# A change to a kernel

A Trainium2 kernel in raw Bass. Each change is traced through the code before it is run; then its result is given, and at the end why.

## The inputs

From the reference program:

~~~python
D_MODEL = 1024
BATCH = 1
SEQ = 512
DEPTH = 1
CHUNK = 64
N_META = 16
Q_BLOCK = 128
HEAD_DIM = 64
H_SB = 8
H_DIFF = 4
D_SB = H_SB * HEAD_DIM
D_DIFF = H_DIFF * 2 * HEAD_DIM
D_MIX = D_SB + D_DIFF
D_IN = 3 * D_SB + 3 * D_DIFF
N_BUCKETS = 32
MAX_DISTANCE = 128
N_EXPERTS = 32
TOP_K = 4
D_FF = D_MODEL
SWIGLU_ALPHA = 1.702
SWIGLU_LIMIT = 7.0
EXPERT_BLOCK = 128
NORM_EPS = 1e-6
SUBLN_EPS = 1e-5
NEG_BIG = -1e30
kernel_name = "hymba_stickbreak_diffattn_gptoss_moe"
_drawn_inputs = setup_inputs
def setup_inputs(seed: int = 0) -> dict:
    key = jax.random.key(seed)
    ks = jax.random.split(key, 20)
    f32 = jnp.float32
    nrm = lambda k, shape, s: jax.random.normal(k, shape, f32) * s
    return {
        "x": nrm(ks[0], (BATCH, SEQ, D_MODEL), 1.0),
        "meta_tokens": nrm(ks[1], (N_META, D_MODEL), 1.0),
        "rel_bias": nrm(ks[2], (N_BUCKETS, H_DIFF), 0.3),
        "attn_norm": 1.0 + nrm(ks[3], (DEPTH, D_MODEL), 0.02),
        "w_in": nrm(ks[4], (DEPTH, D_MODEL, D_IN), D_MODEL ** -0.5),
        "w_out": nrm(ks[5], (DEPTH, D_MIX, D_MODEL), D_MIX ** -0.5),
        "lambda_q1": nrm(ks[6], (DEPTH, HEAD_DIM), 0.1),
        "lambda_k1": nrm(ks[7], (DEPTH, HEAD_DIM), 0.1),
        "lambda_q2": nrm(ks[8], (DEPTH, HEAD_DIM), 0.1),
        "lambda_k2": nrm(ks[9], (DEPTH, HEAD_DIM), 0.1),
        "subln_gain": 1.0 + nrm(ks[10], (DEPTH, 2 * HEAD_DIM), 0.02),
        "ffn_norm": 1.0 + nrm(ks[11], (DEPTH, D_MODEL), 0.02),
        "w_router": nrm(ks[12], (DEPTH, D_MODEL, N_EXPERTS), D_MODEL ** -0.5),
        "b_router": nrm(ks[13], (DEPTH, N_EXPERTS), 0.01),
        "w1": nrm(ks[14], (DEPTH, N_EXPERTS, D_MODEL, 2 * D_FF), D_MODEL ** -0.5),
        "b1": nrm(ks[15], (DEPTH, N_EXPERTS, 2 * D_FF), 0.01),
        "w2": nrm(ks[16], (DEPTH, N_EXPERTS, D_FF, D_MODEL), D_FF ** -0.5),
        "b2": nrm(ks[17], (DEPTH, N_EXPERTS, D_MODEL), 0.01),
        "final_norm": 1.0 + nrm(ks[18], (D_MODEL,), 0.02),
    }
def setup_inputs(seed=0):
    import zlib
    import numpy as np
    out = dict(_drawn_inputs(seed))
    spreads = {}
    factors = {'lambda_k2': 4.229, 'b1': 8.0, 'b2': 8.0, 'final_norm': 2.905}
    for name, (base, spread) in spreads.items():
        noise = np.random.default_rng([zlib.crc32(name.encode()), seed]).standard_normal(out[name].shape)
        drawn = base * np.exp(spread * noise) if base else spread * noise
        out[name] = __import__('jax').numpy.asarray(drawn.astype(out[name].dtype))
    for name, factor in factors.items():
        out[name] = (out[name] * factor).astype(out[name].dtype)
    return out
~~~

## The kernel

This version passes the check below. Parts that the changes do not touch are left out, as marked.

~~~python
import numpy as np
import concourse.bass as bass
from concourse import mybir
from contextlib import ExitStack
F32 = mybir.dt.float32
BF16 = mybir.dt.bfloat16
I32 = mybir.dt.int32
U32 = mybir.dt.uint32
ACT = mybir.ActivationFunctionType
ALU = mybir.AluOpType
AX = mybir.AxisListType
P = 128
D = 1024
KT = D // P
T = 512
TT = T // P
META = 16
NKEY = META + T
HD = 64
HS, HF = 8, 4
NE, TOPK = 32, 4
SLOTS = 32
Q = P // SLOTS
QD = D // Q
THR = T // SLOTS
AHEAD = 64
MAXBLK = (T * TOPK + NE * (SLOTS - 1)) // SLOTS
NG = MAXBLK + 7
CH = 8192
# ... lines 30 to 40 left out
C_ID, C_SLOT, C_EXP, C_D, C_B, C_R, C_CM, C_CA = 0, 128, 160, 161, 162, 163, 164, 165
NCA = 166
# ... lines 43 to 89 left out
        self.eng, self.sem, self.n = eng, sem, 0
# ... lines 91 to 94 left out
def build(nc, I, out):
    ctx = ExitStack()
    with ctx:
        def sb(name, shape, dt=F32):
            return ctx.enter_context(nc.sbuf_tensor("sb_" + name, shape, dt))
        def sem(name):
            return ctx.enter_context(nc.semaphore(name))
# ... lines 102 to 106 left out
        arena = sb("arena", [P, 6 * CH])
# ... lines 108 to 132 left out
        ssd, rinvd, nxd, nyd = (dif[:, ofs + i * HF * TT:ofs + (i + 1) * HF * TT] for i in range(4))
        ofs += 4 * HF * TT
        losc = dif[:, ofs:ofs + 2 * HF * META]
        ofs += 2 * HF * META
# ... lines 137 to 143 stand in the diff
        qs = arena[:, o:o + 4 * T].rearrange("p (f q) -> p f q", f=4)
        o += 4 * T
        qd = arena[:, o:o + 4 * T].rearrange("p (f q) -> p f q", f=4)
        o += 4 * T
        zmask = [arena[:, o + i * ZW:o + (i + 1) * ZW] for i in range(2)]
# ... lines 149 to 184 left out
        work = sb("work", [P, 5 * 512])
        def turned(o):
            return work[:, o:o + QD].rearrange("p (k s) -> p k s", k=KT)
        xg = [work[:, 0:QD], work[:, QD:2 * QD]]
        xT = turned(2 * QD)
# ... lines 190 to 195 stand in the diff
        o += 4 * HD
        identb = work[:, o:o + P // 2].bitcast(BF16)
        o += P // 2
        assert o >= 3 * QD
        ct = work[:, o:o + NCT]
# ... lines 201 to 214 left out
        prow = hot[0:1, 288:288 + NG]
# ... lines 216 to 224 left out
        ca = sb("ca", [P, NCA])
        ident = ca[:, C_ID:C_ID + P]
        ball = sb("ball", [P, 3 * D], BF16)
        g6 = sb("g6", [P, TT, NE, 6], BF16)
        osq = sb("osq", [P, P])[:, :]
        acol = sb("acol", [P, KT])
# ... lines 231 to 237 stand in the diff
        sidx = sb("sidx", [P, NG], I32)
        etab = sb("etab", [1, NG], I32)
        btabi = sb("btabi", [1, NE], I32)
        ptab = sb("ptab", [1, NG - 2], I32)
        order = sb("order", [1, NE], I32)
        gidx = sb("gidx", [P, 2], I32)
        sidc = sb("sidc", [P, 2], I32)
        c6 = sb("c6", [P, 9])
        sm = sb("sm", [P, 50])
        ss, rs, rinv = sm[:, 0:5], sm[:, 5:13], sm[:, 13:18]
        gcol, nlam, lsum = sm[:, 22:23], sm[:, 23:24], sm[:, 24:26]
        nm, nx, ny, eps6, eps5 = sm[:, 29:33], sm[:, 33:34], sm[:, 34:35], sm[:, 35:36], sm[:, 38:39]
        ones1 = sm[:, 39:40]
        nx5, ny5 = sm[:, 40:45], sm[:, 45:50]
        PS = ctx.enter_context(nc.psum_tensor("PS", [P, 8, 512], F32))
        PF = PS[:, :, :].rearrange("p b n -> p (b n)")
        ca_in, cb_in, gain_in, meta_in = sem("ca_in"), sem("cb_in"), sem("gain_in"), sem("meta_in")
        x_in = [sem(f"x_in{t}") for t in range(TT)]
# ... lines 256 to 262 left out
        rinv_ready, eps_ready = sem("rinv_ready"), sem("eps_ready")
# ... lines 264 to 277 left out
        op_done, h_ready, hsq_done, xf_ready = sem("op_done"), sem("h_ready"), sem("hsq_done"), sem("xf_ready")
        xf_out = [sem(f"xf_out{t}") for t in range(TT)]
        spare_out, h_out, xfT_done, xfT_ready = sem("spare_out"), sem("h_out"), sem("xfT_done"), sem("xfT_ready")
        lg_done, e4_in, e4_ready, msk_ready = sem("lg_done"), sem("e4_in"), sem("e4_ready"), sem("msk_ready")
# ... lines 282 to 286 left out
        added = sem("added")
        lg_read, root_ready, scaled = sem("lg_read"), sem("root_ready"), sem("scaled")
        wr_ready, g6_ready = sem("wr_ready"), sem("g6_ready")
        xf_last, late_step, late_gates, rt_ready = sem("xf_last"), sem("late_step"), sem("late_gates"), sem("rt_ready")
        w1_full = [[sem(f"w1_full{par}{c}") for c in range(4)] for par in range(2)]
        w2_full = [[sem(f"w2_full{par}{c}") for c in range(2)] for par in range(2)]
        slots_ready, list_done, list_step, list_ready = (sem("slots_ready"), sem("list_done"),
                                                         sem("list_step"), sem("list_ready"))
        xg_in = [sem("xg_in0"), sem("xg_in1")]
        xT_ready, sel_ready = sem("xT_ready"), sem("sel_ready")
        up_done, y_done = sem("up_done"), sem("y_done")
        w1_read, w2_read = sem("w1_read"), sem("w2_read")
        gat_ready, sig_ready, hid_step, act_ready = sem("gat_ready"), sem("sig_ready"), sem("hid_step"), sem("act_ready")
# ... lines 300 to 305 stand in the diff
        EARLY = 8
        banks = [(2 * (u % 4), 2 * (u % 4) + 1) if g == 1 else (2 * (u % 4),)
                 for u, (g, _) in enumerate(units[:EARLY])]
        banks += [(3,), (4,), (5,), (3,), (4,)]
# ... lines 310 to 325 left out
        def w2v(e, c):
            return I["w2"][e, 2 * c * QD:2 * (c + 1) * QD, :].rearrange("(p j) n -> p j n", j=4)
        def w2d(par, c):
            return w2t(par)[:, 4 * c:4 * c + 4, :]
# ... lines 330 to 334 left out
        def _(sp):
            sp.dma_start(mx, I["meta_tokens"]).then_inc(meta_in, 16)
# ... lines 337 to 355 left out
            sp.dma_start(acc[T:T + SLOTS, :], zmask[0][0:SLOTS, 0:D]).then_inc(spare_out, 16)
            sp.dma_start(xfd[Q * T:Q * T + P, :], zmask[0][:, 0:QD]).then_inc(spare_out, 16)
# ... lines 358 to 360 left out
            def w1_load(e, c):
                sp.dma_start(w1t(e)[:, 2 * c:2 * c + 2, :], w1v(e, c)).then_inc(w1_full[e][c], 16)
# ... lines 363 to 367 left out
            for t in range(TT):
                sp.dma_start(res[:, t, :], I["x"][t * P:(t + 1) * P, :]).then_inc(x_in[t], 16)
# ... lines 370 to 373 left out
            sp.dma_start(wr, I["w_router"].rearrange("(k p) e -> p k e", p=P)).then_inc(rout_in, 16)
            sp.dma_start(br, I["b_router"].to_broadcast([P, NE])).then_inc(rout_in, 16)
            sp.dma_start(fcol, I["ffn_cols"]).then_inc(rout_in, 16)
            sp.wait_ge(o_done, HF * TT)
            sp.dma_start(gain, I["ffn_row"].to_broadcast([P, D])).then_inc(gain_in, 16)
            sp.wait_ge(oT_done, HF)
            for c in range(2, 4):
                w1_load(0, c)
            sp.wait_ge(half_kept, 2 * TT)
            sp.wait_ge(sc_done, 2 * HF * TT)
# ... lines 384 to 392 stand in the diff
                if t == TT - 2:
                    sp.wait_ge(op_done, 2 * TT - 1)
                    sp.dma_start(w2d(0, 0), w2v(0, 0)).then_inc(w2_full[0][0], 16)
# ... lines 396 to 413 stand in the diff
                    e = sp.value_load(order[0:1, bass.ds(2 * i + par, 1)], min_val=0, max_val=NE - 1)
                    last = sp.value_load(btabi[0:1, bass.ds(2 * i + (par - 2), 1)], min_val=1, max_val=MAXBLK)
                    for c in range(4):
                        sp.wait_ge(w1_read, 4 * last + c)
                        sp.dma_start(w1t(par)[:, 2 * c:2 * c + 2, :],
                                     I["w1"][bass.ds(e, 1), c * QD:(c + 1) * QD, :]
                                     .rearrange("e (p j) n -> p (e j) n", j=2)).then_inc(w1_full[par][c], 16)
                    for c in range(2):
                        sp.wait_ge(w2_read if c == 0 else y_done, last)
# ... lines 423 to 436 stand in the diff
        def _(pool):
            step = Steps(pool, pool_step)
            pool.dma_start(cstage, I["cb"]).then_inc(cb_in, 16)
            zero = Steps(pool, zeros_ready)
            zero(nc.gpsimd.memset(arena[:, 3 * CH + 8 * T:3 * CH + 8 * T + 2 * ZW], 0.0))
# ... lines 442 to 459 left out
            nc.gpsimd.memset(ones1, 1.0).then_inc(ball_ready, 1)
            pool.wait_ge(ball_ready, 1)
            for t in range(TT):
                nc.gpsimd.tensor_copy(g6[:, t, :, 3:6], cb[:, B_TOK + 3 * t:B_TOK + 3 * t + 3].unsqueeze(1)
                                      .to_broadcast([P, NE, 3])).then_inc(g6_ready, 1)
# ... lines 465 to 480 left out
            for t in range(2, TT):
# ... lines 482 to 490 left out
                nc.gpsimd.tensor_tensor(part[2], row, part[1], ALU.subtract).then_inc(late_gates, 1)
            def gather(n, b):
                if not (isinstance(n, int) and n == 0):
                    pool.wait_ge(gather_turn, n)
                pool.wait_ge(list_ready, n + 1)
                nc.gpsimd.tensor_tensor(sm[:, 36:37], ones1, ones1, ALU.mult).then_inc(gather_turn, 1)
                pool.indirect_dma_start(out=xg[b], out_offset=None, in_=xfd, in_offset=bass.IndirectOffsetOnAxis(
# ... lines 498 to 536 stand in the diff
            def rsqrt(src, y, n, eps):
                rows = slice(0, src.shape[0])
                step(nc.scalar.activation(y, src, ACT.Ln, scale=1.0 / n, bias=eps[rows]))
                act.activation(y, y, ACT.Exp, scale=-0.5).then_inc(rinv_ready, 1)
            act.preload_act_table_set("natural_log_exp_and_others")
            act.dma_start(ca[:, :], I["ca"]).then_inc(ca_in, 16)
            act.dma_start(ct, I["ct"]).then_inc(ca_in, 16)
            act.dma_start(hot, I["hot"]).then_inc(hot_in, 16)
            act.dma_start(rs[0:NE, 0:HF], I["rel_bias"]).then_inc(hot_in, 16)
            srcs = [mx] + [h[:, t, :] for t in range(TT)]
            act.wait_ge(eps_ready, 3)
            for i in range(5):
                rows = META if i == 0 else P
                act.wait_ge(meta_in if i == 0 else x_in[i - 1], 16)
# ... lines 551 to 553 left out
                act.activation(vreg[0:rows, part * D:(part + 1) * D], srcs[i], ACT.Square,
                               accum_out=ss[0:rows, i:i + 1]).then_inc(ss_done, 1)
# ... lines 556 to 558 left out
            for i in range(5):
                rows = META if i == 0 else P
                act.activation(turnd[0:rows, i, 0:rows], ident[0:rows, 0:rows], ACT.Copy,
                               scale=rinv[0:rows, i:i + 1]).then_inc(diag_ready, 1)
            act.wait_ge(rrow_done, 1)
            act.activation(rrow[:, META:NKEY], PS[:, 1, :], ACT.Copy).then_inc(rrow_ready, 1)
            act.activation(rrow[:, 0:META], PS[:, 3, 0:META], ACT.Copy).then_inc(rrow_ready, 1)
# ... lines 566 to 635 left out
            def diff_squares(i):
# ... lines 637 to 639 left out
                act.activation(osq, oall[:, i, :], ACT.Square,
                               accum_out=ssd[:, i:i + 1]).then_inc(osq_done, 1)
# ... lines 642 to 664 left out
            def token_copy(t):
                act.wait_ge(xfT_done, 2 * t + 2)
                if t >= 2:
                    act.wait_ge(lg_done, t - 1)
                act.activation(stT[t % 2].rearrange("p (b k) n -> p b k n", b=2),
                               PS[:, 4:6, :].rearrange("p b (k n) -> p b k n", k=4),
                               ACT.Copy).then_inc(xfT_ready, 1)
            def choice_exp(t):
                act.wait_ge(e4_in, t + 1)
                if t >= 2:
                    step(act.activation(e4, v8[:, t, 0:TOPK], ACT.Exp, bias=ntop[:, t:t + 1],
                                        accum_out=tot[:, t:t + 1]))
# ... lines 677 to 687 left out
            choice_exp(1)
            choice_exp(2)
            token_root(3)
            choice_exp(3)
# ... lines 692 to 720 stand in the diff
            nc.vector.memset(eps6, 1e-6).then_inc(eps_ready, 1)
            nc.vector.memset(eps5, 1e-5).then_inc(eps_ready, 1)
            nc.vector.memset(ss, 1.0).then_inc(eps_ready, 1)
            nc.vector.memset(sm[:, 26:27], 1.0).then_inc(w1_read, 3)
            def rsqrt(src, y, n, eps, ready, count):
                rows = slice(0, src.shape[0])
                dve.wait_ge(ready, count)
                step(nc.vector.tensor_scalar(nx[rows], src, 1.0 / n, eps, ALU.mult, ALU.add))
                step(nc.vector.tensor_scalar(ny[rows], y, y, nx[rows], ALU.mult, ALU.mult))
                step(nc.vector.tensor_scalar(ny[rows], ny[rows], -0.5, 1.5, ALU.mult, ALU.add))
                step(nc.vector.tensor_tensor(y, y, ny[rows], ALU.mult))
            def rsqrt_units(src, y, nx, ny, n, eps, ready, count):
                dve.wait_ge(ready, count)
                step(nc.vector.tensor_scalar(nx, src, 1.0 / n, eps, ALU.mult, ALU.add))
                step(nc.vector.tensor_tensor(ny, y, y, ALU.mult))
                step(nc.vector.tensor_tensor(ny, ny, nx, ALU.mult))
                step(nc.vector.tensor_scalar(ny, ny, -0.5, 1.5, ALU.mult, ALU.add))
                step(nc.vector.tensor_tensor(y, y, ny, ALU.mult))
# ... lines 739 to 749 left out
            for n, i in enumerate((1, 2, 3, 4, 0)):
                dve.wait_ge(tr_done, n + 1)
                s = 2 * (i % 4) if i else 2
                rows, c0 = (P, META + (i - 1) * P) if i else (META, 0)
# ... lines 754 to 986 left out
            step(nc.vector.scalar_tensor_tensor(junk, PS[0:NE, 7, 0:NE], code, onesf, ALU.is_lt, ALU.mult,
                                                accum_out=rank))
            step(nc.vector.scalar_tensor_tensor(junk, ie0, rank, ct[0:NE, T_PL:T_PL + NE], ALU.is_equal, ALU.mult,
                                                accum_out=place))
# ... lines 991 to 999 left out
            def slot_list(n):
                e = dve.value_load(etab[0:1, n:n + 1] if isinstance(n, int) else etab[0:1, bass.ds(n, 1)],
                                   min_val=0, max_val=NE - 1)
                dve.wait_ge(list_done, n)
                slot_places(e, b64[:, bass.ds(n, 1)])
            def slot_rows(n, b, r):
                if not (isinstance(r, int) and r == 0):
                    dve.wait_ge(xg_in[b], r * 16)
                dve.wait_ge(list_done, n + 1)
                nc.vector.tensor_copy(c6[:, 0:6], PS[:, 5, 0:6]).then_inc(list_step, 1)
                dve.wait_ge(list_step, 5 * n + 1)
                nc.vector.tensor_scalar(c6[:, 6:7], c6[:, 4:5], float(P), c6[:, 3:4], ALU.mult, ALU.add)\
                    .then_inc(list_step, 1)
                nc.vector.tensor_scalar(c6[:, 7:8], c6[:, 5:6], ca[:, C_D:C_D + 1], ca[:, C_B:C_B + 1],
                                        ALU.mult, ALU.add).then_inc(list_step, 1)
                nc.vector.tensor_scalar(c6[:, 8:9], c6[:, 5:6], ca[:, C_R:C_R + 1], ca[:, C_R:C_R + 1],
                                        ALU.mult, ALU.subtract).then_inc(list_step, 1)
                nc.vector.tensor_scalar(gates[:, bass.ds(n, 1)], c6[:, 0:1], c6[:, 1:2], c6[:, 2:3],
                                        ALU.add, ALU.add).then_inc(list_step, 1)
                dve.wait_ge(list_step, 5 * n + 5)
                nc.vector.tensor_scalar(gidx[:, b:b + 1], c6[:, 6:7], float(Q), c6[:, 7:8], ALU.mult, ALU.add)\
# ... lines 1021 to 1026 stand in the diff
            dve.wait_ge(g6_ready, TT)
            dve.wait_ge(late_gates, 2)
            slot_places(0, 0.0)
            step(nc.vector.tensor_scalar(at, ie0, place, None, ALU.is_equal))
            dve.wait_ge(places_done, 1)
# ... lines 1032 to 1039 left out
            step(nc.vector.tensor_copy(ee[:, 1:2], ends[:, 0:1]))
            nc.vector.tensor_tensor(cin, cin, cmp, ALU.subtract).then_inc(cmp_ready, 1)
            dve.wait_ge(tab_done, 1)
            step(nc.vector.tensor_copy(egf[:, :], PS[:, 5, 256:256 + NG]))
            step(nc.vector.tensor_copy(etab[:, :], egf[0:1, :]))
# ... lines 1045 to 1051 stand in the diff
            nc.vector.memset(nx, 0.0).then_inc(tab_ready, 1)
# ... lines 1053 to 1063 stand in the diff
            def hidden(n, b, r):
# ... lines 1065 to 1072 stand in the diff
                nc.vector.scalar_tensor_tensor(gat[b], lin, 1.0, gat[b], ALU.add, ALU.mult).then_inc(act_ready, 1)
# ... lines 1074 to 1125 stand in the diff
            pe.wait_ge(consts_ready, 2)
            pe.wait_ge(hot_in, 32)
            for b in range(2):
                mm(PS[0:HF, b, 0:328], rs[0:NE, 0:HF], hot[:, b * 328:(b + 1) * 328],
                   start=True, stop=True).then_inc(brow_mm, 1)
            for i in (1, 2, 3, 4, 0):
                rows = META if i == 0 else P
                pe.wait_ge(meta_in if i == 0 else x_in[i - 1], 16)
# ... lines 1134 to 1426 left out
            mm(PS[0:NE, 7, 0:NE], onesf, keyd, start=True, stop=True).then_inc(codes_done, 1)
            pe.wait_ge(place_ready, 1)
            mm(PS[0:NE, 7, 0:NE], onesf, keyd, start=True, stop=True).then_inc(places_done, 1)
            def slot_product(n):
                pe.wait_ge(slots_ready, n * 5 + 5)
                for t in range(TT):
                    last = mm(PS[:, 5, 0:6], slots[:, t, :], g6c[:, t, :], start=t == 0, stop=t == TT - 1)
                last.then_inc(list_done, 1)
            slot_product(0)
            pe.wait_ge(nb_ready, 1)
            mm(PS[0:NE, 7, 0:2], later, nb2, start=True, stop=True).then_inc(bs_done, 1)
# ... lines 1438 to 1441 left out
            mm(PS[0:1, 4, 0:NE], ee[:, 1:2], at, start=True, stop=True)
            mm(PS[0:1, 4, NE:2 * NE], ee[:, 0:1], at, start=True, stop=True).then_inc(tab_done, 1)
            def places_of(n):
                both = pe.value_load(ptab[0:1, n:n + 1] if isinstance(n, int) else ptab[0:1, bass.ds(n, 1)],
                                     min_val=0, max_val=AHEAD * NE + NE)
# ... lines 1447 to 1453 stand in the diff
                        pe.wait_ge(w1_full[par][k // 2], (at_place // 2) * 16 + 16)
                    for c in range(Q):
                        last = mm(PS[group(c), b, :].rearrange("p (a n) -> p a n", a=4),
# ... lines 1457 to 1516 stand in the diff
    a, ct, b, hot = shape_constants()
    arrays = {}
    for name, value in inputs.items():
        value = np.ascontiguousarray(value)
        if name in ("x", "w_in", "w_out", "w_router", "w1", "b1", "w2", "b2"):
            value = value[0]
        if name == "final_norm":
            value = value[None]
        arrays["in_" + name] = value
    arrays["in_attn_cols"] = np.ascontiguousarray(arrays["in_attn_norm"].reshape(KT, P).T)
# ... lines 1527 to 1532 stand in the diff
    out = nc.dram_tensor("out", (T, D), F32, kind="ExternalOutput").ap()
    build(nc, aps, out)
    r = run_bass_kernel_spmd(nc, [arrays], core_ids=[0])
    return r.results[0]["out"].reshape(1, T, D)
~~~

## The check

Each version is built for the chip and then run in the instruction-level simulator with its race detector on. The run must end, and the outputs must be finite and agree with the reference within bounds. A version can fail by a data race, a semaphore race, a deadlock, NaN or inf, wrong values, a read of memory that it has not written, or a refusal by the build. The simulator fills memory that was never written with NaN and refuses most reads of bytes that still belong to an earlier tile.

## Change 1, to the kernel above

~~~diff
--- before.py
+++ after.py
@@ -137,7 +137,10 @@
         assert ofs <= CH
         fgain = arena[:, 0:D]
         fh = arena[:, D:5 * D].rearrange("p (t d) -> p t d", t=TT)
-        fsq = arena[:, 5 * D:9 * D].rearrange("p (t d) -> p t d", t=TT)
+        fsq = arena[:, 5 * D:6 * D]
+        tokens = arena[0:2 * SLOTS, 6 * D:6 * D + T]
+        onehot = arena[0:2 * SLOTS, 6 * D + T:6 * D + 2 * T]
+        lastrow = arena[0:2 * SLOTS, 6 * D + 2 * T:6 * D + 2 * T + 1]
         fg = arena[:, 9 * D:13 * D].rearrange("p (t d) -> p t d", t=TT)
         wo = slot(2)
         o = 3 * CH
@@ -190,6 +193,7 @@
         gat = [work[:, 3 * QD:4 * QD], work[:, 4 * QD:5 * QD]]
         actT = turned(5 * QD)
         yb = [work[b * SLOTS:(b + 1) * SLOTS, 6 * QD:10 * QD] for b in range(2)]
+        yboth = work[0:2 * SLOTS, 6 * QD:10 * QD]
         brow = work[0:HF, 0:NREL]
         o = NREL
         lamv = work[:, o:o + 4 * HD].rearrange("p (a d) -> p a d", a=4)
@@ -231,7 +235,7 @@
         g6c = sb("g6c", [P, TT, 6], BF16)
         rk = sb("rk", [P, TT, NE])
         slots = sb("slots", [P, TT, P], BF16)
-        selb = sb("selb", [P, 2, SLOTS], BF16)
+        selb = sb("selb", [P, 3, SLOTS], BF16)
         egf = sb("egf", [P, NG])
         b64 = sb("b64", [P, NG])
         gates = sb("gates", [P, NG])
@@ -300,6 +304,8 @@
         actT_ready, y_ready, y_out = sem("actT_ready"), sem("y_ready"), sem("y_out")
         acc_in, fin_sq, fin_ready, out_out = sem("acc_in"), sem("fin_sq"), sem("fin_ready"), sem("out_out")
         fin_gain, fin_root, fin_odd = sem("fin_gain"), sem("fin_root"), sem("fin_odd")
+        row_done, hot_ready, back_done, fin_sum = sem("row_done"), sem("hot_ready"), sem("back_done"), sem("fin_sum")
+        y_high, sel2_ready = sem("y_high"), sem("sel2_ready")
         units = [(g, i) for g in range(3) for i in range(5 if g == 2 else 4)]
         units += [(g, i) for i in range(4) for g in (3, 4, 5)] + [(5, 4)]
         is_v = [g in (2, 5) and f < 4 for g, f in units]
@@ -384,9 +390,6 @@
             w1_load(1, 0)
             w1_load(1, 2)
             for t in range(TT):
-                if t == TT - 1:
-                    sp.wait_ge(op_done, 2 * TT)
-                    w1_load(1, 3)
                 sp.wait_ge(h_ready, 2 * (t + 1))
                 sp.dma_start(acc[t * P:(t + 1) * P, :],
                              res[:, t, :]).then_inc(h_out, 16)
@@ -396,18 +399,17 @@
                 if t < TT - 1:
                     sp.wait_ge(xf_ready, t + 1)
                 else:
+                    sp.wait_ge(op_done, 2 * TT)
+                    w1_load(1, 3)
                     sp.wait_ge(xf_last, Q)
                 sp.dma_start(token_tile(xfd, t),
                              stage[t % 2]).then_inc(xf_out[t], 16)
+            sp.wait_ge(xg_in[0], 16)
             sp.dma_start(w2d(0, 1), w2v(0, 1)).then_inc(w2_full[0][1], 16)
             sp.wait_ge(h_out, 16 * TT)
             w1_load(1, 1)
-            for t in range(TT):
-                sp.wait_ge(xf_out[t], 16)
-            sp.wait_ge(lg_done, TT)
-            sp.dma_start(w2d(1, 0), w2v(1, 0)).then_inc(w2_full[1][0], 16)
-            sp.wait_ge(late_gates, 2)
-            sp.dma_start(w2d(1, 1), w2v(1, 1)).then_inc(w2_full[1][1], 16)
+            for c in range(2):
+                sp.dma_start(w2d(1, c), w2v(1, c)).then_inc(w2_full[1][c], 16)
             sp.wait_ge(tab_ready, 1)
             with sp.Fori(1, NE // 2) as i:
                 for par in range(2):
@@ -423,14 +425,16 @@
                         sp.dma_start(w2d(par, c),
                                      I["w2"][bass.ds(e, 1), 2 * c * QD:2 * (c + 1) * QD, :]
                                      .rearrange("e (p j) n -> p (e j) n", j=4)).then_inc(w2_full[par][c], 16)
-            nb = sp.value_load(btabi[0:1, NE - 1:NE], min_val=1, max_val=MAXBLK)
-            sp.wait_ge(up_done, nb)
+            nb = sp.value_load(btabi[0:1, NE - 1:NE], min_val=TOPK * T // SLOTS, max_val=MAXBLK)
+            ended = sp.value_load(btabi[0:1, NE - 2:NE - 1], min_val=1, max_val=MAXBLK)
+            sp.wait_ge(w1_read, 4 * ended + 3)
+            sp.dma_start(tokens, I["tokens"].to_broadcast([2 * SLOTS, T])).then_inc(acc_in, 16)
             sp.dma_start(fgain, I["final_norm"].to_broadcast([P, D])).then_inc(acc_in, 16)
-            sp.wait_ge(y_out, nb * 16)
+            sp.wait_ge(added, nb)
             for t in range(TT):
                 sp.dma_start(fh[:, t, :], acc[t * P:(t + 1) * P, :]).then_inc(x_in[t], 16)
             for t in range(TT):
-                sp.wait_ge(fin_odd if t % 2 else fin_ready, t // 2 + 1)
+                sp.wait_ge(*((fin_ready, 1), (fin_ready, 2), (fin_odd, 1), (fin_ready, 3))[t])
                 sp.dma_start(out[t * P:(t + 1) * P, :], fg[:, t, :]).then_inc(out_out, 16)
             sp.wait_ge(out_out, 16 * TT)
         @block.gpsimd
@@ -498,39 +502,54 @@
                     ap=gidx[:, b:b + 1], axis=0)).then_inc(xg_in[b], 16)
             def scatter(n, b):
                 pool.wait_ge(scatter_turn, n + 1)
-                pool.wait_ge(y_ready, 5 * n + 5)
+                pool.wait_ge(y_ready, 3 * n + 3)
+                pool.wait_ge(y_high, 2 * n + 2)
                 nc.gpsimd.tensor_tensor(sm[:, 37:38], ones1, ones1, ALU.mult).then_inc(scatter_turn, 1)
                 pool.indirect_dma_start(out=acc, out_offset=bass.IndirectOffsetOnAxis(
                     ap=sidc[0:SLOTS, b:b + 1], axis=0), in_=yb[b], in_offset=None,
                     compute_op=ALU.add).then_inc(y_out, 16)
+            def landed(n):
+                pool.wait_ge(added, n + 2)
+                pool.wait_ge(y_out, n * 16 + 16)
+                nc.gpsimd.tensor_tensor(sm[:, 21:22], ones1, ones1, ALU.mult).then_inc(added, 1)
             pool.wait_ge(spare_out, 32)
             for t in range(TT):
                 pool.wait_ge(xf_out[t], 16)
             gather(0, 0)
             gather(1, 1)
             pool.wait_ge(tab_ready, 1)
-            nb = pool.value_load(btabi[0:1, NE - 1:NE], min_val=1, max_val=MAXBLK)
-            for n in (2, 3, 4):
-                pool.wait_ge(xT_ready, n - 1)
-                gather(n, n % 2)
+            nb = pool.value_load(btabi[0:1, NE - 1:NE], min_val=TOPK * T // SLOTS, max_val=MAXBLK)
             pool.wait_ge(h_out, 16 * TT)
             nc.gpsimd.tensor_tensor(sm[:, 37:38], ones1, ones1, ALU.mult).then_inc(scatter_turn, 1)
             nc.gpsimd.tensor_tensor(sm[:, 21:22], ones1, ones1, ALU.mult).then_inc(added, 2)
+            for n in (2, 3):
+                pool.wait_ge(xT_ready, n - 1)
+                gather(n, n % 2)
             scatter(0, 0)
-            with pool.Fori(0, MAXBLK // 2) as i:
-                for b in range(2):
-                    g = 2 * i + (1 + b)
-                    with pool.If(g < nb):
-                        pool.wait_ge(xT_ready, g + 3)
-                        gather(g + 4, 1 - b)
-                        pool.wait_ge(added, g + 1)
-                        pool.wait_ge(y_out, g * 16)
-                        nc.gpsimd.tensor_tensor(sm[:, 21:22], ones1, ones1, ALU.mult).then_inc(added, 1)
-                        scatter(g, 1 - b)
+            pool.wait_ge(xT_ready, 3)
+            gather(4, 0)
+            landed(0)
+            scatter(1, 1)
+            landed(1)
+            def pass_on(g, b):
+                pool.wait_ge(xT_ready, g + 2)
+                gather(g + 3, 1 - b)
+                scatter(g, b)
+                landed(g)
+            with pool.Fori(1, MAXBLK // 2) as i:
+                g = 2 * i
+                with pool.If(g + 2 < nb):
+                    pass_on(g, 0)
+                    with pool.If(g + 3 < nb):
+                        pass_on(g + 1, 1)
                     pool.nop()
-            pool.wait_ge(xg_in[0], (nb + 5) // 2 * 16)
-            pool.wait_ge(xg_in[1], (nb + 4) // 2 * 16)
-            pool.wait_ge(y_out, nb * 16)
+                pool.nop()
+            pool.wait_ge(acc_in, 32)
+            for t in (0, 2):
+                pool.wait_ge(fin_sum, t + 1)
+                nc.gpsimd.tensor_tensor(fg[:, t, :], fh[:, t, :], fgain, ALU.mult).then_inc(fin_gain, 1)
+            pool.wait_ge(xg_in[0], (nb + 2) // 2 * 16)
+            pool.wait_ge(xg_in[1], (nb + 1) // 2 * 16)
         @block.scalar
         def _(act):
             step = Steps(act, act_step)
@@ -692,29 +711,53 @@
             def sigmoid(n, b):
                 act.wait_ge(gat_ready, n + 1)
                 act.activation(PS[:, 2 + b, 0:QD], gat[b], ACT.Sigmoid, scale=HID_ALPHA).then_inc(sig_ready, 1)
+            def high_outputs(n, b):
+                act.wait_ge(y_done, n + 1)
+                act.wait_ge(added, n + 1)
+                for c in (2, 3):
+                    rows = slice(c * SLOTS, (c + 1) * SLOTS)
+                    act.activation(yb[b][:, c * QD:(c + 1) * QD], PS[rows, 4 + 2 * b, 0:QD], ACT.Copy,
+                                   scale=gates[rows, bass.ds(n, 1)]).then_inc(y_high, 1)
+            def final_norm():
+                act.preload_act_table_set("natural_log_exp_and_others")
+                n0 = step.n
+                for t in range(TT):
+                    act.wait_ge(fin_sum, t + 1)
+                    if t >= 1:
+                        act.wait_ge(fin_sq, t)
+                    act.activation(fsq, fh[:, t, :], ACT.Square, accum_out=ss[:, t:t + 1]).then_inc(fin_sq, 1)
+                    act.wait_ge(fin_sq, t + 1)
+                    if t % 2 == 1:
+                        u = t - 1
+                        rsqrt(ss[:, u:u + 2], rinv[:, u:u + 2], D, eps6)
+                act.wait_ge(fin_root, 2)
+                act.wait_ge(fin_gain, 2)
+                act.activation(fg[:, 2, :], fg[:, 2, :], ACT.Copy, scale=rinv[:, 2:3]).then_inc(fin_odd, 1)
+                step.n = n0
             act.wait_ge(tab_ready, 1)
-            nb = act.value_load(btabi[0:1, NE - 1:NE], min_val=1, max_val=MAXBLK)
+            nb = act.value_load(btabi[0:1, NE - 1:NE], min_val=TOPK * T // SLOTS, max_val=MAXBLK)
             sigmoid(0, 0)
-            with act.Fori(0, (MAXBLK + 1) // 2) as i:
-                for b in range(2):
-                    g = 2 * i + b
-                    with act.If(g < nb):
-                        act.preload_act_table(ACT.Sigmoid)
-                        with act.If(g + 1 < nb):
-                            sigmoid(g + 1, 1 - b)
-                        act.nop()
+            sigmoid(1, 1)
+            sigmoid(2, 0)
+            high_outputs(0, 0)
+            high_outputs(1, 1)
+            def act_block(g, b):
+                act.preload_act_table(ACT.Sigmoid)
+                with act.If(g + 1 < nb):
+                    sigmoid(g + 1, 1 - b)
+                    high_outputs(g, b)
+                with act.Else():
+                    high_outputs(g, b)
+                    final_norm()
+                act.nop()
+            with act.Fori(1, (MAXBLK + 1) // 2) as i:
+                g = 2 * i
+                with act.If(g < nb):
+                    act_block(g, 0)
+                    with act.If(g + 1 < nb):
+                        act_block(g + 1, 1)
                     act.nop()
-            act.preload_act_table_set("natural_log_exp_and_others")
-            for u in (0, 2):
-                for t in (u, u + 1):
-                    act.wait_ge(x_in[t], 48)
-                    act.activation(fsq[:, t, :], fh[:, t, :], ACT.Square, accum_out=ss[:, t:t + 1]).then_inc(fin_sq, 1)
-                act.wait_ge(fin_sq, u + 2)
-                rsqrt(ss[:, u:u + 2], rinv[:, u:u + 2], D, eps6)
-            for u in (0, 2):
-                act.wait_ge(fin_root, u // 2 + 1)
-                act.activation(fg[:, u + 1, :], fg[:, u + 1, :], ACT.Copy, scale=rinv[:, u + 1:u + 2])\
-                    .then_inc(fin_odd, 1)
+                act.nop()
         @block.vector
         def _(dve):
             step = Steps(dve, dve_step)
@@ -1021,6 +1064,10 @@
                     .then_inc(list_ready, 1)
                 nc.vector.tensor_tensor(sidx[:, bass.ds(n, 1)], c6[:, 6:7], c6[:, 8:9], ALU.subtract)\
                     .then_inc(idx_kept, 1)
+            def turn_rows(b, r):
+                dve.wait_ge(xg_in[b], r * 16 + 16)
+                nc.vector.transpose(xT.rearrange("p (c j) s -> p c j s", j=2),
+                                    xg[b].rearrange("p (c q j) -> p c j q", c=Q, j=2)).then_inc(xT_ready, 1)
             dve.wait_ge(rank_done, 2)
             step(nc.vector.scalar_tensor_tensor(rk[:, :, :], PS[:, 6, 64:64 + P].rearrange("p (t e) -> p t e", t=TT),
                                                 1.0, msk, ALU.add, ALU.mult))
@@ -1045,7 +1092,8 @@
             step(nc.vector.tensor_tensor(b64[:, :], ct[:, T_I32:T_I32 + NG], PS[:, 5, 128:128 + NG], ALU.subtract))
             step(nc.vector.tensor_copy(prow, PS[0:1, 5, 0:NG]))
             slot_list(1)
-            step(nc.vector.scalar_tensor_tensor(ptab[:, :], prow[:, 2:NG], float(AHEAD), prow[:, 0:NG - 2],
+            turn_rows(0, 0)
+            step(nc.vector.scalar_tensor_tensor(ptab[:, :], prow[:, 1:NG - 1], float(AHEAD), prow[:, 0:NG - 2],
                                                 ALU.mult, ALU.add))
             step(nc.vector.tensor_copy(order[:, :], PS[0:1, 4, NE:2 * NE]))
             step(nc.vector.tensor_copy(btabi[:, :], PS[0:1, 4, 0:NE]))
@@ -1053,11 +1101,9 @@
             def selector(n, b):
                 nc.vector.tensor_scalar(selb[:, b, :], ca[:, C_EXP:C_EXP + 1].to_broadcast([P, SLOTS]),
                                         egf[:, bass.ds(n, 1)], None, ALU.is_equal).then_inc(sel_ready, 1)
-            def turn_rows(b, r):
-                dve.wait_ge(xg_in[b], r * 16 + 16)
-                nc.vector.transpose(xT.rearrange("p (c j) s -> p c j s", j=2),
-                                    xg[b].rearrange("p (c q j) -> p c j q", c=Q, j=2)).then_inc(xT_ready, 1)
             def turn_hidden(n, b):
+                if not (isinstance(n, int) and n == 0):
+                    dve.wait_ge(y_done, n)
                 dve.wait_ge(act_ready, n + 1)
                 nc.vector.transpose(actT.rearrange("p (c j) s -> p c j s", j=4),
                                     gat[b].rearrange("p (c q j) -> p c j q", c=2, j=4)).then_inc(actT_ready, 1)
@@ -1065,8 +1111,8 @@
                 gate, lin = PS[:, b, 0:QD], PS[:, b, QD:2 * QD]
                 dve.wait_ge(up_done, n + 1)
                 nc.vector.tensor_scalar(gat[b], gate, HID_LIMIT, None, ALU.min).then_inc(gat_ready, 1)
+                turn_rows(1 - b, r)
                 nc.vector.tensor_scalar(lin, lin, HID_LIMIT, -HID_LIMIT, ALU.min, ALU.max).then_inc(hid_step, 1)
-                turn_rows(1 - b, r)
                 dve.wait_ge(sig_ready, n + 1)
                 nc.vector.tensor_tensor(gat[b], gat[b], PS[:, 2 + b, 0:QD], ALU.mult).then_inc(hid_step, 1)
                 dve.wait_ge(hid_step, 2 * n + 2)
@@ -1074,52 +1120,91 @@
             def outputs(n, b):
                 dve.wait_ge(y_done, n + 1)
                 dve.wait_ge(added, n + 1)
-                for c in range(Q):
+                for c in (0, 1):
                     rows = slice(c * SLOTS, (c + 1) * SLOTS)
-                    nc.vector.tensor_scalar(yb[b][:, c * QD:(c + 1) * QD], PS[rows, 4, 0:QD],
+                    nc.vector.tensor_scalar(yb[b][:, c * QD:(c + 1) * QD], PS[rows, 4 + 2 * b, 0:QD],
                                             gates[rows, bass.ds(n, 1)], None, ALU.mult).then_inc(y_ready, 1)
                 nc.vector.tensor_copy(sidc[:, b:b + 1], sidx[:, bass.ds(n, 1)]).then_inc(y_ready, 1)
-            nb = dve.value_load(btabi[0:1, NE - 1:NE], min_val=1, max_val=MAXBLK)
+            nb = dve.value_load(btabi[0:1, NE - 1:NE], min_val=TOPK * T // SLOTS, max_val=MAXBLK)
+            def last_places():
+                dve.wait_ge(acc_in, 32)
+                for b in range(2):
+                    n = nb - 2 + (nb + b) % 2
+                    rows = slice(b * SLOTS, (b + 1) * SLOTS)
+                    nc.vector.tensor_copy(lastrow[rows, :], sidx[rows, bass.ds(n, 1)]).then_inc(row_done, 1)
+                dve.wait_ge(row_done, 2)
+                nc.vector.tensor_scalar(onehot, tokens, lastrow, None, ALU.is_equal).then_inc(hot_ready, 1)
+            def final_roots(u):
+                y, nx, ny = rinv[:, u:u + 2], nx5[:, u:u + 2], ny5[:, u:u + 2]
+                dve.wait_ge(fin_sq, u + 2)
+                step(nc.vector.tensor_scalar(nx, ss[:, u:u + 2], 1.0 / D, 1e-6, ALU.mult, ALU.add))
+                dve.wait_ge(rinv_ready, 2 + TT + 1 + u // 2)
+                step(nc.vector.tensor_tensor(ny, y, y, ALU.mult))
+                step(nc.vector.tensor_tensor(ny, ny, nx, ALU.mult))
+                step(nc.vector.tensor_scalar(ny, ny, -0.5, 1.5, ALU.mult, ALU.add))
+                nc.vector.tensor_tensor(y, y, ny, ALU.mult).then_inc(fin_root, 1)
+                dve.wait_ge(fin_root, u // 2 + 1)
+            def final_rows(t):
+                nc.vector.scalar_tensor_tensor(fg[:, t, :], fh[:, t, :], rinv[:, t:t + 1], fgain, ALU.mult, ALU.mult)\
+                    .then_inc(fin_ready, 1)
+            def final_norm():
+                n0 = step.n
+                for t in range(TT):
+                    dve.wait_ge(back_done, t + 1)
+                    dve.wait_ge(x_in[t], 48)
+                    nc.vector.tensor_tensor(fh[:, t, :], PF[:, t * D:(t + 1) * D], fh[:, t, :], ALU.add)\
+                        .then_inc(fin_sum, 1)
+                dve.wait_ge(fin_sum, TT)
+                final_roots(0)
+                dve.wait_ge(fin_gain, 1)
+                nc.vector.tensor_scalar(fg[:, 0, :], fg[:, 0, :], rinv[:, 0:1], None, ALU.mult).then_inc(fin_ready, 1)
+                final_rows(1)
+                final_roots(2)
+                final_rows(3)
+                step.n = n0
             selector(0, 0)
             selector(1, 1)
-            turn_rows(0, 0)
             slot_rows(1, 1, 0)
             slot_list(2)
+            nc.vector.tensor_scalar(selb[:, 2, :], ca[:, C_EXP:C_EXP + 1].to_broadcast([P, SLOTS]),
+                                    egf[:, 2:3], None, ALU.is_equal).then_inc(sel2_ready, 1)
+            hidden(0, 0, 0)
+            turn_hidden(0, 0)
             slot_rows(2, 0, 1)
             slot_list(3)
-            hidden(0, 0, 0)
-            turn_hidden(0, 0)
+            hidden(1, 1, 1)
             slot_rows(3, 1, 1)
             slot_list(4)
-            with dve.Fori(0, (MAXBLK + 1) // 2) as i:
-                for b in range(2):
-                    g = 2 * i + b
-                    with dve.If(g < nb):
-                        with dve.If(g + 1 < nb):
-                            hidden(g + 1, 1 - b, i + 1)
-                        with dve.Else():
-                            turn_rows(b, i + 1)
-                        dve.nop()
-                        slot_rows(g + 4, b, i + 2)
-                        slot_list(g + 5)
-                        outputs(g, b)
-                        with dve.If(g + 1 < nb):
-                            turn_hidden(g + 1, 1 - b)
-                        dve.nop()
-                        selector(g + 2, b)
+            hidden(2, 0, 1)
+            turn_hidden(1, 1)
+            outputs(0, 0)
+            selector(2, 0)
+            slot_rows(4, 0, 2)
+            slot_list(5)
+            turn_hidden(2, 0)
+            outputs(1, 1)
+            selector(3, 1)
+            def dve_block(g, b, i):
+                with dve.If(g + 1 < nb):
+                    hidden(g + 1, 1 - b, i + 1)
+                    slot_rows(g + 3, 1 - b, i + 2 if b else i + 1)
+                    turn_hidden(g + 1, 1 - b)
+                    outputs(g, b)
+                    slot_list(g + 4)
+                    selector(g + 2, b)
+                with dve.Else():
+                    last_places()
+                    outputs(g, b)
+                    final_norm()
+                dve.nop()
+            with dve.Fori(1, (MAXBLK + 1) // 2) as i:
+                g = 2 * i
+                with dve.If(g < nb):
+                    dve_block(g, 0, i)
+                    with dve.If(g + 1 < nb):
+                        dve_block(g + 1, 1, i)
                     dve.nop()
-            dve.wait_ge(acc_in, 16)
-            for u in (0, 2):
-                for t in (u, u + 1):
-                    dve.wait_ge(x_in[t], 48)
-                    nc.vector.tensor_tensor(fg[:, t, :], fh[:, t, :], fgain, ALU.mult).then_inc(fin_gain, 1)
-            for u in (0, 2):
-                rsqrt_units(ss[:, u:u + 2], rinv[:, u:u + 2], nx5[:, u:u + 2], ny5[:, u:u + 2], D, 1e-6,
-                            rinv_ready, 2 + TT + 1 + u // 2)
-                dve.wait_ge(fin_gain, u + 2)
-                nc.vector.tensor_scalar(nx5[:, 4:5], rinv[:, u:u + 1], 1.0, None, ALU.mult).then_inc(fin_root, 1)
-                nc.vector.tensor_scalar(fg[:, u, :], fg[:, u, :], rinv[:, u:u + 1], None, ALU.mult)\
-                    .then_inc(fin_ready, 1)
+                dve.nop()
         @block.tensor
         def _(pe):
             mm = nc.tensor.matmul
@@ -1447,7 +1532,7 @@
                 return both % AHEAD, both // AHEAD
             def group(c):
                 return slice(c * SLOTS, (c + 1) * SLOTS)
-            def up(g, at_place, par, b):
+            def up(g, at_place, par, b, s=None):
                 w = w1t(par).rearrange("p k (a c n) -> p k a c n", a=4, c=Q)
                 for k in range(KT):
                     if k % 2 == 0:
@@ -1457,60 +1542,87 @@
                                   xT[:, k, :], w[:, k, :, c, :], start=k == 0, stop=False)
                     if k % 2 == 1:
                         last.then_inc(w1_read, 1)
-                pe.wait_ge(sel_ready, g + 1)
+                if s is None:
+                    pe.wait_ge(sel_ready, g + 1)
                 bias1 = ball[:, 0:2 * D].rearrange("p (a c n) -> p a c n", a=4, c=Q)
                 for c in range(Q):
-                    last = mm(PS[group(c), b, :].rearrange("p (a n) -> p a n", a=4), selb[:, b, :],
+                    last = mm(PS[group(c), b, :].rearrange("p (a n) -> p a n", a=4), selb[:, b if s is None else s, :],
                               bias1[:, :, c, :], start=False, stop=True)
                 last.then_inc(up_done, 1)
-            def up_of(g, at_place, b):
+            def up_of(g, at_place, b, s=None):
                 pe.wait_ge(xT_ready, g + 1)
                 with pe.If(at_place % 2 == 0):
-                    up(g, at_place, 0, b)
+                    up(g, at_place, 0, b, s)
                 with pe.Else():
-                    up(g, at_place, 1, b)
+                    up(g, at_place, 1, b, s)
                 pe.nop()
-            def down(g, at_place, par):
+            def down(g, at_place, par, b):
+                pe.wait_ge(sel_ready, g + 1)
+                if not (isinstance(g, int) and g < 2):
+                    pe.wait_ge(y_high, 2 * g - 2)
+                y = PS[:, 4 + 2 * b, 0:QD]
+                for n in range(Q):
+                    mm(y[group(n), :], selb[:, b, :], ball[:, 2 * D + n * QD:2 * D + (n + 1) * QD],
+                       start=True, stop=False)
+                pe.wait_ge(actT_ready, g + 1)
                 w = w2t(par)
                 for k in range(KT):
                     if k % 4 == 0:
                         pe.wait_ge(w2_full[par][k // 4], (at_place // 2) * 16 + 16)
                     for n in range(Q):
-                        last = mm(PS[group(n), 4, 0:QD], actT[:, k, :],
+                        last = mm(y[group(n), :], actT[:, k, :],
                                   w[:, k, n * QD:(n + 1) * QD], start=False, stop=k == KT - 1)
                     if k == 3:
                         last.then_inc(w2_read, 1)
                 last.then_inc(y_done, 1)
-            def finish_block(g, at_place, par, b):
-                slot_product(g + 4)
-                pe.wait_ge(sel_ready, g + 2)
-                for n in range(Q):
-                    mm(PS[group(n), 4, 0:QD], selb[:, b, :], ball[:, 2 * D + n * QD:2 * D + (n + 1) * QD],
-                       start=True, stop=False)
-                pe.wait_ge(actT_ready, g + 1)
-                down(g, at_place, par)
+            def down_of(g, at_place, b):
+                with pe.If(at_place % 2 == 0):
+                    down(g, at_place, 0, b)
+                with pe.Else():
+                    down(g, at_place, 1, b)
+                pe.nop()
+            def add_back():
+                pe.wait_ge(hot_ready, 1)
+                pe.wait_ge(y_ready, 3 * nb)
+                pe.wait_ge(y_high, 2 * nb)
+                for t in range(TT):
+                    for n in range(2):
+                        last = mm(PS[:, 2 * t + n, :], onehot[:, t * P:(t + 1) * P],
+                                  yboth[:, n * 512:(n + 1) * 512], start=True, stop=True)
+                    last.then_inc(back_done, 1)
             slot_product(1)
             pe.wait_ge(xT_ready, 1)
             up(0, 0, 0, 0)
             pe.wait_ge(tab_ready, 1)
-            nb = pe.value_load(btabi[0:1, NE - 1:NE], min_val=1, max_val=MAXBLK)
+            nb = pe.value_load(btabi[0:1, NE - 1:NE], min_val=TOPK * T // SLOTS, max_val=MAXBLK)
             slot_product(2)
-            up_of(1, places_of(1)[0], 1)
+            first, second = places_of(1)
+            up_of(1, first, 1)
             slot_product(3)
-            with pe.Fori(0, (MAXBLK + 1) // 2) as i:
-                for b in range(2):
-                    g = 2 * i + b
-                    with pe.If(g < nb):
-                        here, following = places_of(g)
-                        with pe.If(here % 2 == 0):
-                            finish_block(g, here, 0, b)
-                        with pe.Else():
-                            finish_block(g, here, 1, b)
-                        pe.nop()
-                        with pe.If(g + 2 < nb):
-                            up_of(g + 2, following, b)
-                        pe.nop()
+            pe.wait_ge(sel2_ready, 1)
+            pe.wait_ge(act_ready, 1)
+            up_of(2, second, 0, 2)
+            slot_product(4)
+            down(0, 0, 0, 0)
+            down_of(1, first, 1)
+            def pe_block(g, b):
+                here, following = places_of(g)
+                with pe.If(g + 1 < nb):
+                    up_of(g + 1, following, 1 - b)
+                    slot_product(g + 3)
+                    down_of(g, here, b)
+                with pe.Else():
+                    down_of(g, here, b)
+                    add_back()
+                pe.nop()
+            with pe.Fori(1, (MAXBLK + 1) // 2) as i:
+                g = 2 * i
+                with pe.If(g < nb):
+                    pe_block(g, 0)
+                    with pe.If(g + 1 < nb):
+                        pe_block(g + 1, 1)
                     pe.nop()
+                pe.nop()
 def kernel(**inputs):
     import concourse.bacc as bacc
     from concourse.bass_utils import run_bass_kernel_spmd
@@ -1527,6 +1639,7 @@
     arrays["in_ffn_cols"] = np.ascontiguousarray(arrays["in_ffn_norm"].reshape(KT, P).T)
     arrays["in_ffn_row"] = np.ascontiguousarray(
         arrays["in_ffn_norm"].reshape(Q, Q, D // Q // Q).swapaxes(0, 1).reshape(1, D))
+    arrays["in_tokens"] = np.arange(T, dtype=np.float32)[None]
     arrays |= {"in_ca": a, "in_ct": ct, "in_cb": b, "in_hot": hot}
     nc = bacc.Bacc("TRN2", target_bir_lowering=False, num_devices=1, dynamic_dma_scratch_size=7168)
     aps = {n[3:]: nc.dram_tensor(n, v.shape, F32, kind="ExternalInput").ap() for n, v in arrays.items()}
~~~

### Trace

1. The diff in order.
- Arena: `fsq` shrinks to one row block. `tokens`, `onehot` and `lastrow` are new at 6D to 6D+2T+1, on 64 partitions.
- `yboth` views both `yb` halves. `selb` gains a third plane. Six semaphores are new.
- SP: `w1_load(1, 3)` moves. One `xg_in[0]` wait replaces the `xf_out`, `lg_done` and `late_gates` waits. The tail waits `w1_read` and `added`.
- Pool: scatters only to block nb-3, with `landed`; two `fg` multiplies at the end.
- ACT: `high_outputs` reads banks 4 and 6, rows 64-127; `final_norm` sits in an Else.
- DVE: `turn_rows(0, 0)` moves earlier, `ptab` pairs n with n+1, the pipeline is reordered, and `last_places` and the final sums are new.
- PE: up(g+1) precedes down(g), down alternates banks 4 and 6, and `add_back` fills banks 0-7. `in_tokens` is a new input.

2. Does SP lose an order? Gather 0 follows the pool's waits on every `xf_out`. Its `list_ready` 1 comes from DVE after `dve.wait_ge(late_gates, 2)` and after routing, which needs the router logits. So `xg_in[0]` at 16 carries the removed waits. Gather 2 needs `xT_ready` 1, which needs that same 16, so no other increment can meet it. `w1_load(1, 3)` keeps `op_done`. Closed.

3. Scatter counts. `added` starts at 2 and `landed(n)` adds one after `y_out` reaches 16n+16. MAXBLK is 3040//32 = 95, so the pool loop has i = 1..46 and g = 2..92, with `g + 2 < nb`. Blocks 0..nb-3 land, so `added` ends at nb, which is SP's wait. Writing `yb` for g waits `added` g+1, i.e. block g-2 landed. Each scatter is issued after the previous one landed, as the Trainium skill's DMA page requires of accumulating DMAs on the same bytes. Counts agree.

4. Gathers. Blocks 0..4 come first, then g+3 up to nb: nb+1 in all. Even ones number (nb+2)//2 and odd ones (nb+1)//2, as in the closing waits. Gather g+3 waits `xT_ready` g+2, so block g+1 has left its buffer. `slot_rows(5, 1, 2)` waits for gathers 1 and 3; `slot_rows(6, 0, 3)` for 0, 2 and 4. `hidden(3, 1, 2)` turns block 4 after the third gather into buffer 0. The last `hidden(nb-1)` turns block nb, which is gathered in `pass_on(nb-3)`. All exist.

5. Does the prologue deadlock?
- DVE's moved `turn_rows(0, 0)` needs gather 0, whose `list_ready` 1 must precede it. The `slot_rows(0)` call is in left-out lines, and nothing printed places it after `slot_list(1)`.
- `hidden(0)` needs up 0, then `turn_hidden(0)`. `slot_rows(2)` needs `slot_product(2)`, which PE issues before up 1. `slot_rows(3)` needs product 3, issued after up 1; its `slot_list(3)` precedes `hidden(1)`.
- Up 2 waits `sel2_ready`, `act_ready` 1 and `xT_ready` 3, from `hidden(1)`. `hidden(2)` then runs, while PE does product 4 and down 0 (`actT_ready` 1).
- `turn_hidden(1)` waits `y_done` 1, and `turn_hidden(2)` waits 2, after down 1. ACT issues sigmoids 0, 1, 2 before `high_outputs(0)`, and no sigmoid among them needs a high output.
No cycle.

6. A middle trip, g=2. PE up 3 needs `xT_ready` 4 (`hidden(2)`) and `sel_ready` 4 (`selector(3, 1)`, after `outputs(1)`). Product 5 needs `slots_ready` 30, from `slot_list(5)`. Down 2 needs `actT_ready` 3 and `y_high` 2. DVE `outputs(2)` needs `added` 3, hence scatter 0, which needs `y_ready` 3 and `y_high` 2. Weight loads: with one block per place, up(3) at place 3 needs SP past w2 of place 2, which needs `y_done` 1; down 0 precedes. `ptab` holds prow[n+1]·64+prow[n], and `places_of(1)` gives places 1 and 2. Closed.

7. PSUM hazards.
- Bank 4/6 reuse by down(g): ACT's reads of g-2 are covered by `y_high` 2g-2. DVE's reads are covered by `selector(g)`, queued behind `outputs(g-2)` on the strict FIFO the skill states for VectorE.
- DVE reads quadrants 0-1 and ACT quadrants 2-3 of the bank; the skill's PSUM page states different quadrants do not collide.
- Bank 0 for up 2: `act_ready` 1 follows the last read of `lin`. Later ups are covered by `sel_ready`, since the selector follows `turn_hidden`'s `act_ready` wait.
- Bank 5: `slot_list(g+3)` follows `slot_rows(g+2)`'s copy, and product g+3 waits for it.
- Banks 4 and 6 held earlier tables; DVE read those before `tab_ready`.

8. SBUF hazards in the loop. `selb` plane 0 is rewritten for block 2 after `y_done` 1, and up 2 uses plane 2, so nothing reads a half-changed plane. `actT` waits `y_done` n. `gates` for block n precede `turn_hidden(n)`, whose `actT_ready` reaches ACT through `y_done`. The moved transpose touches work columns 512-768, below `ct` by the assertion `o >= 3 * QD`.

9. Are the last two blocks summed correctly? For even nb, b=0 takes nb-2; for odd nb, b=0 takes nb-1. Parity matches each `yb` half. The b=1 half reads sidx rows 32-63. `gates[rows]` is applied per 32-row group, so the slot list must repeat per group. An unused slot has its row moved by `C_R`, whose table is left out; even a stray match would add a gate-zero row, provided unused gates are zero. Contraction over 64 rows, N=512, one bank each: legal.

10. Does the tail overwrite live weights? SP waits `w1_read` 4·ended+3: DVE's initial 3 plus four per block through place 30, so parity-0 up-weights are free while place 31 uses parity 1. The new buffers lie in columns 0..13D = 13312, under the 16384 of one w1 buffer. That w1t(0) starts at column 0 is in left-out lines; nothing printed contradicts it.

11. `add_back` waits `hot_ready`, `y_ready` 3nb and `y_high` 2nb, so every bank's last reader is behind it: sigmoid products and list rows precede `hot_ready` on DVE. `fh` comes after `added` nb. `tokens` and `fgain` give `acc_in` 32, awaited by DVE and pool before use.

12. Final norm. `fin_sum` t+1 gates ACT's squares and the pool's rows 0 and 2. `rinv_ready` 7 and 8 match the earlier offset. Pool's two `fin_gain` gate DVE's row 0 and ACT's row 2, the latter also after `fin_root` 2. `fin_ready` 1, 2, 3 are rows 0, 1, 3 and `fin_odd` 1 is row 2, exactly SP's tuple. `step.n = n0` keeps both emitted copies at one count, of which only one runs. The x loads' 48 is unchanged.

13. Bounds: `slot_list(g+4)` reaches index 99 below NG = 102, `ptab` index 95 below 100. `nb` is at least 2048/32 = 64, so the new minimum holds. The extra SBUF is 64 bytes per partition.

14. Forecast: a pass. The riskiest new access is the early tail load over the parity-0 weights, closed by `sp.wait_ge(w1_read, 4 * ended + 3)`, with the left-out w1t layout as the residual doubt.

Verdict before the run: it passes the check (chance of passing: 80 in 100).

### Result

The version passed the check. It also gave the right result on a Trainium2 chip.

## Why change 1 passed

A near version failed with a data race:

~~~text
RaceCondition: Single-core race (core 0)
READ(sb_work) without proper synchronization with prior op WRITE(sb_work) that updates xg_in0 to 48, but this READ only waited on xg_in0 >= 32. The prior op is SDMA packets on SWDGE queue 0 (qPoolDynamic) engines 0,1,2,3,4,5,6,7,8,9,10,11,12,13,14,15 (#9 on engine 0).
Prior Instruction I-499 :  PL DMACopy out=[dt.float32@sb_work_set:[[2560, 128], [1, 256]]] in=[dt.float32@xfd_set:[[256, 2176], [1, 256]], dt.int32@sb_gidx_set:[[2, 128], [1, 1]], R[Pool_last_index_497]] queue=qPoolDynamic mode=Copy oob_is_err=True cce_op=AluOpType.bypass single_packet=False ant_dge_precooked=False  update:S[xg_in0]+=16
[cut]
~~~

From that version to this one:

~~~diff
--- before.py
+++ after.py
@@ -1187,5 +1187,5 @@
             def dve_block(g, b, i):
                 with dve.If(g + 1 < nb):
-                    hidden(g + 1, 1 - b, i + 1 if b else i)
+                    hidden(g + 1, 1 - b, i + 1)
                     slot_rows(g + 3, 1 - b, i + 2 if b else i + 1)
                     turn_hidden(g + 1, 1 - b)
~~~

The easiest place to break is the row transpose in the reordered DVE loop. `hidden(g + 1, 1 - b, r)` calls `turn_rows(1 - b, r)` with its own `b` already flipped, so it turns block g+2 out of `xg[b]` and waits `xg_in[b]` for `r * 16 + 16`.

With g = 2i and b = 0, block 2i+2 is gather number i+2 into buffer 0, so the wait must be 16(i+2), which is `r = i + 1`. With b = 1, block 2i+3 is also number i+2 into buffer 1. `hidden(g + 1, 1 - b, i + 1)` is right for both.

The near version passed `i` for b = 0. At i = 1 it waits 32, while gather 4 raises `xg_in0` to 48. The message states exactly this pair of values for a READ of `sb_work` against the Pool DMACopy. The printed part does not name the reader, but the changed argument `r` reaches only the wait in `turn_rows`, so it is the transpose of `xg[0]`. Nothing else orders them: `gather(4, 0)` being issued does not mean it has landed.

The rule is in the message, and the Trainium skill's DMA page gives the same one: only the full completion count shows that the data has landed.

The trace in hindsight. The forecast was right. Step 4 decided it: "`hidden(3, 1, 2)` turns block 4 after the third gather into buffer 0" is the count the near version got wrong. It ran only the b = 0 branch on that line; b = 1 needs the same `i + 1`.

Step 13 is false twice. "reaches index 99" should be 97: `g + 1 < nb` with nb at most 95 gives g at most 93. "index 95" should be 94, the largest g below 95. Both stay inside 102 and 100.

Step 7 gives a false reason in "Later ups are covered by `sel_ready`": in `up` that wait stands after the matmuls over `k`, which already write the bank. What covers up g+1 is `down(g-1)`, earlier on the PE queue: it waits `actT_ready` g, which follows `turn_hidden`'s wait for `act_ready` g. Up 2 has no `down` before it and is covered by its own `act_ready` wait.

Steps 5, 9 and 10 rested partly on left-out lines: `slot_rows(0)`, the `C_R` table and the `w1t` layout. The pass shows no fault there in the simulator, and the chip result was also right.

To carry over. When a software pipeline over two buffers is reordered, work out for each parity which block the helper really reads after its index flip, and count the DMA completions into that buffer against the awaited value.
